# A change to a kernel

A Trainium2 kernel in raw Bass. Each change is traced through the code before it is run; then its result is given, and at the end why.

## The inputs

From the reference program:

~~~python
D_MODEL = 1024
BATCH = 1
SEQ = 2048
DEPTH = 1
DEC_BATCH = 8
DEC_SEQ = 1
PAST_LEN = 16384
PAGE_SIZE = 128
D_MIX = D_MODEL
W_A = D_MIX // 2
H_A = 4
DH_A = W_A // H_A
W_B = D_MIX - W_A
G_B = 4
DG_B = W_B // G_B
CHUNK_B = 128
MLSTM_CHUNK = 128
CONV_W = 4
QK_W = 2 * W_A
D_IN = QK_W + 2 * W_A + 2 * H_A + 2 * W_B
SPLIT_POINTS = (QK_W, QK_W + W_A, QK_W + 2 * W_A, QK_W + 2 * W_A + H_A, QK_W + 2 * W_A + 2 * H_A, QK_W + 2 * W_A + 2 * H_A + W_B)
N_GROUPS = 4
EXPERTS_PER_GROUP = 8
N_EXPERTS = N_GROUPS * EXPERTS_PER_GROUP
TOP_K_IN_GROUP = 2
D_FF_EXPERT = D_MODEL // 2
MOE_BLOCK = 128
PLE_DIM = 256
EPS = 1e-6
kernel_name = 'hymba_mlstm_chunkmlp_hmoe_step'
_drawn_inputs = setup_inputs
def setup_inputs(seed: int = 0) -> dict:
    key = jax.random.key(seed)
    ks = iter(jax.random.split(key, 48))
    def nrm(shape, scale):
        return scale * jax.random.normal(next(ks), shape, jnp.float32)
    def gain(shape):
        return 1.0 + nrm(shape, 0.05)
    f_bias = jnp.linspace(3.0, 6.0, H_A, dtype=jnp.float32)[None, :] + nrm((DEPTH, H_A), 0.1)
    return {
        'x_prompt': nrm((BATCH, SEQ, D_MODEL), 1.0),
        'x_sample': nrm((DEC_BATCH, DEC_SEQ, D_MODEL), 1.0),
        'state_C': nrm((DEPTH, DEC_BATCH, H_A, DH_A, DH_A), 0.3),
        'state_n': nrm((DEPTH, DEC_BATCH, H_A, DH_A), 0.3),
        'state_m': jax.random.uniform(next(ks), (DEPTH, DEC_BATCH, H_A), jnp.float32, -1.0, 2.0),
        'state_conv': nrm((DEPTH, DEC_BATCH, CONV_W - 1, QK_W), 1.0),
        'p_prompt': nrm((DEPTH, BATCH, SEQ, PLE_DIM), 1.0),
        'p_sample': nrm((DEPTH, DEC_BATCH, DEC_SEQ, PLE_DIM), 1.0),
        'norm_mix_g': gain((DEPTH, D_MODEL)),
        'w_in': nrm((DEPTH, D_MODEL, D_IN), D_MODEL ** -0.5),
        'conv_w': nrm((DEPTH, CONV_W, QK_W), CONV_W ** -0.5),
        'conv_b': nrm((DEPTH, QK_W), 0.02),
        'b_igate': nrm((DEPTH, H_A), 0.1),
        'b_fgate': f_bias,
        'hnorm_g': gain((DEPTH, W_A)),
        'vnorm_g': gain((DEPTH, W_B)),
        'w_s': nrm((DEPTH, G_B, CHUNK_B, CHUNK_B), CHUNK_B ** -0.5),
        'b_s': 1.0 + nrm((DEPTH, G_B, CHUNK_B), 0.1),
        'w_out': nrm((DEPTH, D_MIX, D_MODEL), D_MIX ** -0.5),
        'norm_ffn_g': gain((DEPTH, D_MODEL)),
        'router_g_w': nrm((DEPTH, D_MODEL, N_GROUPS), D_MODEL ** -0.5),
        'router_g_b': nrm((DEPTH, N_GROUPS), 0.01),
        'router_e_w': nrm((DEPTH, D_MODEL, N_EXPERTS), D_MODEL ** -0.5),
        'router_e_b': nrm((DEPTH, N_EXPERTS), 0.01),
        'w1': nrm((DEPTH, N_EXPERTS, D_MODEL, D_FF_EXPERT), D_MODEL ** -0.5),
        'w3': nrm((DEPTH, N_EXPERTS, D_MODEL, D_FF_EXPERT), D_MODEL ** -0.5),
        'w2': nrm((DEPTH, N_EXPERTS, D_FF_EXPERT, D_MODEL), D_FF_EXPERT ** -0.5),
        'w_ple': nrm((DEPTH, PLE_DIM, D_MODEL), PLE_DIM ** -0.5),
        'ple_norm_g': gain((DEPTH, D_MODEL)),
        'w_ple_gate': nrm((DEPTH, D_MODEL, D_MODEL), D_MODEL ** -0.5),
        'final_norm_g': gain((D_MODEL,)),
    }
def setup_inputs(seed=0):
    import zlib
    import numpy as np
    out = dict(_drawn_inputs(seed))
    spreads = {}
    factors = {'router_g_b': 8.0, 'router_e_b': 4.867}
    for name, (base, spread) in spreads.items():
        noise = np.random.default_rng([zlib.crc32(name.encode()), seed]).standard_normal(out[name].shape)
        drawn = base * np.exp(spread * noise) if base else spread * noise
        out[name] = __import__('jax').numpy.asarray(drawn.astype(out[name].dtype))
    for name, factor in factors.items():
        out[name] = (out[name] * factor).astype(out[name].dtype)
    return out
~~~

## The kernel

This version passes the check below. Parts that the changes do not touch are left out, as marked.

~~~python
from contextlib import ExitStack
import concourse.bass as bass
from concourse import mybir
F32 = mybir.dt.float32
F32R = mybir.dt.float32r
I32 = mybir.dt.int32
ALU = mybir.AluOpType
ACT = mybir.ActivationFunctionType
AX = mybir.AxisListType.X
P = 128
D = 1024
KD = D // P
SEQ = 2048
NT = SEQ // P
NS = 8
# ... lines 16 to 57 left out
def program(nc, a, o):
    with ExitStack() as whole:
# ... lines 60 to 98 left out
        with ExitStack() as body:
            w_hi += [body.enter_context(nc.sbuf_tensor(f"w_hi{s}", [P, PART], F32R)) for s in range(2, SLOTS)]
            w_lo += [body.enter_context(nc.sbuf_tensor(f"w_lo{s}", [P, PART], F32R)) for s in range(2, SLOTS)]
            with ExitStack() as mix_scope:
# ... lines 103 to 913 left out
                with ExitStack() as two_scope:
# ... lines 915 to 967 left out
                    (route_steps, gv_steps, rstd_h_steps, tok_steps, rank_steps, wst_ready, xr_loaded, ha_loaded,
                     h_stored, hn_stored, v_out, u_in, vb_in, gelu_sq, gelu_w, gelu_in, gelu_tanh, gelu_ready, gv_sq, gv_rstd,
                     vn_ready, z_mm, z_used, mix_ready, mix_tp, mixT_hi_ready, mixT_lo_ready, y_mm, h_ready, h_sq, h_rstd, hn_ready, hn_tp,
                     hnT_ready, log_mm, g_neg, e_diff, e_exp, oh_ready, pos_mm, idx_ready, scattered, prep2_tp, prep2_in, o_hi, o_lo) = [
                         sem(n) for n in (
                             "route_steps gv_steps rstd_h_steps tok_steps rank_steps wst_ready xr_loaded ha_loaded "
                             "h_stored hn_stored v_out u_in vb_in gelu_sq gelu_w gelu_in gelu_tanh gelu_ready gv_sq gv_rstd "
                             "vn_ready z_mm z_used mix_ready mix_tp mixT_hi_ready mixT_lo_ready y_mm h_ready h_sq h_rstd hn_ready hn_tp "
# ... lines 976 to 980 left out
                    def tiles(step, behind={}, within={}):
                        def loop(eng):
                            def run(u, r, r_next, r_last):
                                if u in within:
                                    step(u, r, r_next, r_last, within[u])
                                else:
                                    step(u, r, r_next, r_last)
# ... lines 988 to 1006 left out
                    with nc.Block() as block:
                        @block.sync
                        def _(sp_):
# ... lines 1010 to 1014 left out
                            def keep_hn(u, r):
                                sp_.wait_ge(hn_ready, u + 1)
                                sp_.dma_start(hn_dram[bass.ds(u * P, r), :], hn[0:r, :]).then_inc(hn_stored, 16)
                            def step(u, r, r_next, r_last):
                                if past(u, 0):
                                    keep_hn(u - 1, r_last)
                                if r_next == P:
                                    sp_.wait_ge(vb_mm, u + 2)
                                    load_split_x(sp_, u + 2)
                                if r_next:
                                    sp_.wait_ge(mix_tp, u + 1)
                                    if r_next == NS:
                                        sp_.wait_ge(d_ha_kept, 16)
                                    load_ha(u + 1, r_next)
                                sp_.wait_ge(h_ready, u + 1)
                                if r_next:
                                    load_rows(u + 1, r_next)
# ... lines 1032 to 1083 left out
                                sp_.dma_start(d_o8, s_dram[3]).then_inc(d_tokens, 16)
                                sp_.dma_start(d_g8, a["hnorm_g"][0, :].partition_broadcast(NS)).then_inc(d_tokens, 16)
                            def keep_samples():
                                sp_.wait_ge(d_ha, 1)
                                sp_.dma_start(ha_dram[NT * P:NT * P + NS, :], d_h8).then_inc(d_ha_kept, 16)
                            load_samples()
                            tiles(step, {2: keep_state, 3: keep_m, 4: lambda: keep_c(1), 5: lambda: keep_c(2), 6: lambda: keep_c(3), 7: lambda: keep_c(4),
                                         8: lambda: keep_c(5), 9: lambda: keep_c(6), 10: keep_row, 11: load_heads, 13: keep_samples})(sp_)
                            sp_.wait_ge(d_out, 32)
                            sp_.wait_ge(vn_ready, NTILE)
                            sp_.dma_start(o["v_s"][0].rearrange("b s (h c) -> (b s) h c", h=H), vn[0:NS, :, :]).then_inc(v_out, 16)
                            keep_hn(NT, NS)
                            sp_.wait_ge(h_stored, 16 * NTILE)
                            sp_.wait_ge(hn_stored, 16 * NTILE)
                            sp_.wait_ge(v_out, 16)
                        @block.tensor
                        def _(pe):
                            def project_u(u):
                                pe.wait_ge(x2_loaded, 32 * u + 32)
                                if past(u, 0):
                                    pe.wait_ge(u_in, u)
                                project(pe, A, 0).then_inc(u_mm, 1)
                            def project_vb(u, between=None):
                                if past(u, 0):
                                    pe.wait_ge(vb_in, u)
                                project(pe, B, 1, between=between).then_inc(vb_mm, 1)
                            def chunk_mlp(u):
                                pe.wait_ge(vn_ready, u + 1)
                                if past(u, 1):
                                    pe.wait_ge(idx_ready, u - 1)
                                for g in range(H):
                                    ins = pe.matmul(heads(SS)[:, g, :], wst[:, g, :], vn[:, g, :], start=True, stop=True)
                                ins.then_inc(z_mm, 1)
                            def hn_transposes(u, r, mixed=0):
                                pe.wait_ge(hn_ready, u + 1)
                                pe.wait_ge(mixT_lo_ready, 2 * (u + mixed) + 2)
                                transposes(pe, hn, r).then_inc(hn_tp, 1)
                            def mix_transposes(u, r):
                                pe.wait_ge(mix_ready, u + 1)
                                pe.wait_ge(ha_loaded, 16 * u + 16)
                                if isinstance(u, int) and u == NT:
                                    pe.wait_ge(mixT_lo_ready, 2 * u)
                                elif past(u, 0):
                                    pe.wait_ge(hnT_ready, 2 * u)
                                transposes(pe, mix, r).then_inc(mix_tp, 1)
                            def logits(u, r):
                                pe.wait_ge(hnT_ready, 2 * u + 2)
                                if past(u, 0):
                                    pe.wait_ge(g_neg, u)
                                for k in range(KD):
                                    ins = pe.matmul(LOG[0:r, :], hnT[:, k, 0:r], rw[:, k, :], start=(k == 0), stop=(k == KD - 1))
                                ins.then_inc(log_mm, 1)
                            def out_projection(u, between=None):
                                if past(u, 0):
                                    pe.wait_ge(h_ready, u)
                                for n in range(2):
                                    wh, wl = (b[2 + n][:, :].rearrange("p (k n) -> p k n", k=KD) for b in (w_hi, w_lo))
                                    for k in range(KD):
                                        if not past(u, 0) and k % 2 == 0:
                                            pe.wait_ge(o_lo, n * PIECES + k // 2 + 1)
                                        if n == 0 and k % 4 == 0:
                                            pe.wait_ge(mixT_hi_ready, 2 * u + k // 4 + 1)
                                        pe.matmul(Q[n][:, :], mixT_hi[:, k, :], wh[:, k, :], start=(k == 0), stop=False)
                                        pe.matmul(Q[n][:, :], mixT_hi[:, k, :], wl[:, k, :], start=False, stop=False)
                                    if n == 0:
                                        pe.wait_ge(mixT_lo_ready, 2 * u + 2)
                                    for k in range(KD):
                                        ins = pe.matmul(Q[n][:, :], mixT_lo[:, k, :], wh[:, k, :], start=False, stop=(k == KD - 1))
                                    ins.then_inc(y_mm, 1)
                                    if n == 0 and between:
                                        between()
                            def positions(u, r, z_seen):
                                pe.wait_ge(oh_ready, u + 1)
                                pe.wait_ge(z_used, z_seen)
                                pe.matmul(POS[0:r, :], tri[0:r, 0:r], taken[0:r, :], start=True, stop=False)
                                pe.matmul(POS[0:r, :], ones[:, 0:r], seen[:, :], start=False, stop=True).then_inc(pos_mm, 1)
# ... lines 1160 to 1167 stand in the diff
                                if not past(u, 0):
                                    project_vb(u + 1)
                                    pe.wait_ge(wst_ready, 1)
                                chunk_mlp(u)
                                if past(u, 0):
                                    project_vb(u + 1, lambda: hn_transposes(u - 1, r_last))
                                mix_transposes(u, r)
                                if past(u, 0):
                                    logits(u - 1, r_last)
                                out_projection(u)
                                if past(u, 0):
                                    positions(u - 1, r_last, u + 1)
                            pe.wait_ge(prep2_loaded, 32)
                            for g in range(H):
                                pe.transpose(heads(SS)[:, g, :], wsraw[:, g, :], ident[:, :])
                            pe.transpose(PS[7][:, 0:H], bsr, ident[0:H, 0:H]).then_inc(prep2_tp, 1)
                            pe.wait_ge(small_loaded, 16 * 8)
                            tiles(step)(pe)
                            hn_transposes(NT, NS)
                            logits(NT, NS)
                            pe.wait_ge(idx_ready, NT)
                            positions(NT, NS, NT)
                            pe.wait_ge(idx_ready, NTILE)
                            pe.matmul(POS, ones[:, :], seen[:, :], start=True, stop=True).then_inc(pos_mm, 1)
                        @block.scalar
                        def _(act):
                            def copy(out, in_):
                                return act.activation(out, in_, ACT.Copy)
                            def take_u(u, r, bank=A):
                                act.wait_ge(u_mm, u + 1)
                                if past(u, 0):
                                    act.wait_ge(gelu_ready, u)
                                copy(uv[0:r, 0, :], bank[0:r, :]).then_inc(u_in, 1)
                            def take_vb(u, r, bank=B):
                                act.wait_ge(vb_mm, u + 1)
                                copy(uv[0:r, 1, :], bank[0:r, :]).then_inc(vb_in, 1)
                            def mix_halves(u, r):
                                act.wait_ge(mix_tp, u + 1)
                                if past(u, 0):
                                    act.wait_ge(y_mm, 2 * u)
                                for half in range(2):
                                    copy(mixT_hi[:, 4 * half:4 * half + 4, 0:r], heads(T[half])[:, :, 0:r]).then_inc(mixT_hi_ready, 1)
                            def hn_halves(u, r):
                                act.wait_ge(hn_tp, u + 1)
                                if past(u, 0):
                                    act.wait_ge(log_mm, u)
                                for half in range(2):
                                    copy(hnT[:, 4 * half:4 * half + 4, 0:r], heads(T[half])[:, :, 0:r]).then_inc(hnT_ready, 1)
                            def gelu_t(u, r):
                                act.wait_ge(gelu_in, u + 1)
                                act.activation(gt[0:r, :, :], ge[0:r, :, :], ACT.Tanh, scale=GELU_C).then_inc(gelu_tanh, 1)
                            def v_squares(u, r):
                                act.wait_ge(gelu_ready, u + 1)
                                for h in range(H):
                                    ins = act.activation(junk[0:r, h * P:(h + 1) * P], ge[0:r, 1, h * P:(h + 1) * P], ACT.Square,
                                                         accum_out=stat[0:r, 16 + h:17 + h])
                                ins.then_inc(gv_sq, 1)
                            def square_h(u, r):
                                act.wait_ge(h_ready, u + 1)
                                act.activation(junk[0:r, :], h_sb[0:r, :], ACT.Square, accum_out=stat[0:r, 8:9]).then_inc(h_sq, 1)
                            def routing_exps(u, r):
                                act.wait_ge(g_neg, u + 1)
                                act.activation(rs[0:r, 4:8], lg[0:r, 0:NG], ACT.Exp, bias=rs[0:r, 0:1], accum_out=rs[0:r, 1:2])
                                act.wait_ge(e_diff, u + 1)
                                act.activation(rs[0:r, 9:10], rs[0:r, 8:9], ACT.Exp).then_inc(e_exp, 1)
                            def step(u, r, r_next, r_last):
                                if r_next:
                                    take_u(u + 1, r_next)
                                    if past(u, 0):
                                        hn_halves(u - 1, r_last)
                                    else:
                                        out_hi(act, 5)
                                        out_hi(act, 6)
# ... lines 1241 to 1255 stand in the diff
                            copy(wsraw[:, :, :], heads(SS)).then_inc(prep2_in, 1)
                            copy(bst[:, :], PS[7][:, 0:H]).then_inc(prep2_in, 1)
                            out_hi(act, 0)
                            gelu_t(0, P)
                            out_hi(act, 1)
                            out_hi(act, 2)
                            v_squares(0, P)
                            out_hi(act, 3)
                            out_hi(act, 4)
                            def sample_gates():
                                act.wait_ge(d_gate, 1)
                                act.activation(G(8), G(7), ACT.Exp, scale=-1.0).then_inc(d_act, 1)
                                act.wait_ge(d_act, 1)
                                act.activation(G(8), G(8), ACT.Ln, bias=1.0).then_inc(d_act, 1)
                            def sample_exps():
                                act.wait_ge(d_mt, 1)
                                act.activation(G(11, 3), G(11, 3), ACT.Exp).then_inc(d_act, 1)
                            def sample_squares():
                                act.wait_ge(d_tokens, 48)
                                for h in range(H):
                                    act.activation((d_q, d_k, d_prod, d_kw)[h][0:NS, :], d_h8[:, h * P:(h + 1) * P], ACT.Square, accum_out=G(20 + h)[0:NS])
                                act.activation(d_o8, d_o8, ACT.Tanh, scale=0.5).then_inc(d_act, 1)
                            tiles(step, {0: sample_gates, 1: sample_exps, 12: sample_squares})(act)
                            hn_halves(NT, NS)
                            routing_exps(NT, NS)
                        @block.vector
                        def _(dve):
                            TT, TS, STT = dve.tensor_tensor, dve.tensor_scalar, dve.scalar_tensor_tensor
                            def norm_h(u, r):
                                dve.wait_ge(h_rstd, u + 1)
                                if past(u, 0):
                                    dve.wait_ge(hn_stored, 16 * u)
                                    dve.wait_ge(hn_tp, u)
                                STT(hn[0:r, :], h_sb[0:r, :], stat[0:r, 9:10], gffn_b[0:r, :], ALU.mult, ALU.mult).then_inc(hn_ready, 1)
                            def mlp_out(u, r):
                                if past(u, 0):
                                    dve.wait_ge(mix_tp, u)
                                if r == P:
                                    dve.wait_ge(z_mm, u + 1)
                                    TT(zz[:, :, :], heads(SS), bst[:, :].unsqueeze(2).to_broadcast([P, H, P]), ALU.add).then_inc(z_used, 1)
                                    dve.wait_ge(z_used, u + 1)
                                else:
                                    dve.wait_ge(vn_ready, u + 1)
                                    for n, (src, op) in enumerate(((vn, ALU.mult), (zz, ALU.add))):
                                        TT(zz[0:r, :, :], src[0:r, :, :], first_s[:, n, :].unsqueeze(2).to_broadcast([r, H, P]), op).then_inc(z_used, 1)
                                        dve.wait_ge(z_used, u + n + 1)
                                STT(mix[0:r, 512:], ge[0:r, 0, :], 0.5, zz[0:r, :, :].rearrange("p h n -> p (h n)"), ALU.mult, ALU.mult).then_inc(mix_ready, 1)
                            def mix_rest(u, r):
                                for half in range(2):
                                    dve.wait_ge(mixT_hi_ready, 2 * u + half + 1)
                                    TT(mixT_lo[:, 4 * half:4 * half + 4, 0:r], heads(T[half])[:, :, 0:r],
                                       mixT_hi[:, 4 * half:4 * half + 4, 0:r].bitcast(F32), ALU.subtract).then_inc(mixT_lo_ready, 1)
                            def gelu_w3(u, r):
                                dve.wait_ge(gelu_w, u + 1)
                                TT(ge[0:r, :, :], ge[0:r, :, :], uv[0:r, :, :], ALU.mult).then_inc(gelu_in, 1)
                            def gelu(u, r):
                                dve.wait_ge(gelu_tanh, u + 1)
                                STT(ge[0:r, :, :], gt[0:r, :, :], 1.0, uv[0:r, :, :], ALU.add, ALU.mult).then_inc(gelu_ready, 1)
                            def norm_v(u, r):
                                dve.wait_ge(gv_rstd, u + 1)
                                if past(u, 0):
                                    dve.wait_ge(z_mm, u)
                                for g in range(H):
                                    ins = STT(vn[0:r, g, :], ge[0:r, 1, g * P:(g + 1) * P], stat[0:r, 20 + g:21 + g], vng_b[0:r, g * P:(g + 1) * P],
                                              ALU.mult, ALU.mult)
                                ins.then_inc(vn_ready, 1)
                            def residual(u, r):
                                dve.wait_ge(xr_loaded, 16 * u + 16)
                                if past(u, 0):
                                    dve.wait_ge(h_stored, 16 * u)
                                for n in range(2):
                                    dve.wait_ge(y_mm, 2 * u + n + 1)
                                    ins = TT(h_sb[0:r, n * 512:(n + 1) * 512], Q[n][0:r, :], xr_sb[0:r, n * 512:(n + 1) * 512], ALU.add)
                                ins.then_inc(h_ready, 1)
                            def route_1(u, r):
# ... lines 1331 to 1346 left out
                                st.settle()
                                st.do(TS(rt[0:r, 0, 0:NG], rt[0:r, 0, 0:NG], -BIG, None, ALU.add))
                                st.settle()
                                e8 = lambda ap: ap.rearrange("p (g e) -> p g e", g=NG)
                                st.do(TT(e8(rt[0:r, 1, :]), e8(e), rt[0:r, 0, 0:NG].unsqueeze(2).to_broadcast([r, NG, EPG]), ALU.add))
                                st.settle()
                                for n in range(2):
                                    top, head = rs[0:r, 10 + n:11 + n], rs[0:r, 12 + n:13 + n]
                                    logit = rt[0:r, 1 + n, :]
                                    onehot = (rt[0:r, 4, :], rt[0:r, 5, :])[n]
                                    st.do(dve.tensor_reduce(top, logit, AX, ALU.max))
                                    st.settle()
                                    st.do(STT(rt[0:r, 3, :], logit, top, rank32[0:r, :], ALU.is_equal, ALU.mult))
                                    st.settle()
                                    st.do(dve.tensor_reduce(head, rt[0:r, 3, :], AX, ALU.max))
                                    st.settle()
                                    st.do(TS(onehot, rt[0:r, 3, :], head, None, ALU.is_equal))
                                    st.settle()
                                    if n == 0:
                                        st.do(STT(rt[0:r, 2, :], onehot, -BIG, logit, ALU.mult, ALU.add))
                                        st.settle()
                                TT(rs[0:r, 8:9], rs[0:r, 11:12], rs[0:r, 10:11], ALU.subtract).then_inc(e_diff, 1)
                                st.do(dve.tensor_copy(lead[0:r, :, bass.ds(u, 1)].rearrange("p w a -> p (w a)"), rs[0:r, 12:14]))
                                TT(taken[0:r, :], rt[0:r, 4, :], rt[0:r, 5, :], ALU.add).then_inc(oh_ready, 1)
                                dve.wait_ge(e_exp, u + 1)
                                st.do(dve.reciprocal(rs[0:r, 14:15], rs[0:r, 1:2]))
                                st.do(TS(rs[0:r, 15:16], rs[0:r, 9:10], 1.0, None, ALU.add))
                                st.settle()
                                st.do(dve.reciprocal(rs[0:r, 16:17], rs[0:r, 15:16]))
                                st.settle()
                                return st
                            def route_2(u, r, st):
                                st.do(TT(rs[0:r, 17:18], rs[0:r, 16:17], rs[0:r, 14:15], ALU.mult))
                                st.settle()
                                st.do(TT(rs[0:r, 18:19], rs[0:r, 17:18], rs[0:r, 9:10], ALU.mult))
                                st.settle()
                                st.do(dve.tensor_copy(wtok[0:r, :, bass.ds(u, 1)].rearrange("p w a -> p (w a)"), rs[0:r, 17:19]))
                                dve.wait_ge(pos_mm, u + 1)
                                st.do(TT(rt[0:r, 3, :], POS[0:r, :], ecap[0:r, :], ALU.add))
                                st.settle()
                                for n in range(2):
                                    st.do(dve.tensor_tensor_reduce(rt[0:r, 1 + n, :], rt[0:r, 4 + n, :], rt[0:r, 3, :], 1.0, 0.0,
                                                                   ALU.mult, ALU.add, rs[0:r, 20 + n:21 + n]))
                                st.settle()
                                if not isinstance(u, int) or u > 0:
                                    dve.wait_ge(scattered, 32 * u)
                                st.do(dve.tensor_copy(place[0:r, :, bass.ds(u, 1)].rearrange("p w a -> p (w a)"), rs[0:r, 20:22]))
                                st.do(TT(seen[0:r, :], seen[0:r, :], taken[0:r, :], ALU.add))
                                st.settle()
                                dve.tensor_copy(idx[0:r, :], rs[0:r, 20:22]).then_inc(idx_ready, 1)
                                st.end()
                            def sample_c(c):
                                rows_ = slice(c * VC, (c + 1) * VC)
                                C = d_c[c % 2]
                                dve.wait_ge(d_state, 1)
                                if c:
                                    dve.wait_ge(d_c_steps, 3 * c)
                                TT(d_tmp, d_k.unsqueeze(1).to_broadcast([P, VC, P]), d_wv[:, rows_].unsqueeze(2).to_broadcast([P, VC, P]),
                                   ALU.mult).then_inc(d_c_steps, 1)
                                dve.wait_ge(d_c_loaded, 16 * c + 16)
                                dve.wait_ge(d_c_steps, 3 * c + 1)
                                STT(C, C, G(11), d_tmp, ALU.mult, ALU.add).then_inc(d_c_new, 1)
                                dve.wait_ge(d_c_new, c + 1)
                                TT(d_tmp, C, d_q.unsqueeze(1).to_broadcast([P, VC, P]), ALU.mult).then_inc(d_c_steps, 1)
                                dve.wait_ge(d_c_steps, 3 * c + 2)
                                dve.tensor_reduce(d_num[:, rows_], d_tmp, AX, ALU.add).then_inc(d_c_steps, 1)
                                if c == CHUNKS - 1:
                                    dve.wait_ge(d_norm, 1)
                                    dve.wait_ge(d_c_steps, 3 * CHUNKS)
                                    TS(d_row, d_num, G(18), None, ALU.mult).then_inc(d_h, 1)
                            def step(u, r, r_next, r_last, sample=None):
                                if r_next:
                                    if past(u, 0):
                                        norm_h(u - 1, r_last)
                                    mlp_out(u, r)
                                    if not past(u, 0):
# ... lines 1423 to 1432 stand in the diff
                                    out_lo(dve, 6)
                                    out_lo(dve, 7)
                                if r_next:
# ... lines 1436 to 1442 stand in the diff
                            gelu_w3(0, P)
                            out_lo(dve, 0)
                            gelu(0, P)
                            out_lo(dve, 1)
                            out_lo(dve, 2)
                            norm_v(0, P)
                            out_lo(dve, 3)
                            out_lo(dve, 4)
                            dve.wait_ge(prep2_in, 2)
# ... lines 1452 to 1458 stand in the diff
                            TS(blk[:, 0, :], POS, float(P - 1), None, ALU.add).then_inc(rank_steps, 1)
                            tl(1)
                            TS(blk[:, 1, :], blk[:, 0, :], 7, None, ALU.arith_shift_right).then_inc(rank_steps, 1)
                            tl(2)
                            TS(rt[:, 0, :], blk[:, 1, :], 1.0, None, ALU.max).then_inc(rank_steps, 1)
                            tl(3)
                            dve.tensor_tensor_scan(rt[:, 1, :], ones[:, 0:NE], rt[:, 0, :], 0.0, ALU.mult, ALU.add).then_inc(rank_steps, 1)
                            tl(4)
                            TT(rt[:, 2, :], rt[:, 1, :], rt[:, 0, :], ALU.subtract).then_inc(rank_steps, 1)
                            tl(5)
                            dve.tensor_copy(blk[:, 0, :], rt[:, 2, :]).then_inc(rank_steps, 1)
                            dve.tensor_copy(blk[:, 1, :], rt[:, 1, :]).then_inc(rank_steps, 1)
                            STT(rt[:, 3, :], rt[:, 2, :], float(P), ecap[:, :], ALU.mult, ALU.subtract).then_inc(rank_steps, 1)
                            tl(8)
                            k0 = 8
                            hot = uv[:, :, :].rearrange("p a n -> p (a n)")[:, 0:NTILE * NE].rearrange("p (t e) -> p t e", e=NE)
                            for w in range(2):
                                TT(hot, lead[:, w, :].unsqueeze(2).to_broadcast([P, NTILE, NE]),
                                   rank32[:, :].unsqueeze(1).to_broadcast([P, NTILE, NE]), ALU.is_equal).then_inc(rank_steps, 1)
                                tl(k0 + 1)
                                TT(hot, hot, rt[:, 3, :].unsqueeze(1).to_broadcast([P, NTILE, NE]), ALU.mult).then_inc(rank_steps, 1)
                                tl(k0 + 2)
                                dve.tensor_reduce(rowbase[:, w, :], hot, AX, ALU.add).then_inc(rank_steps, 1)
                                k0 += 3
                                tl(k0)
                            STT(yrow[:, :, :], rowbase[:, :, :], float(P), place[:, :, :], ALU.add, ALU.add).then_inc(rank_steps, 1)
                            tl(15)
                        @block.gpsimd
                        def _(pool):
                            def gelu_squares(u, r, between=None):
                                hold(pool, vb_in, u + 1)
                                hold(pool, u_in, u + 1)
                                if past(u, 0):
                                    hold(pool, mix_ready, u)
                                pool.tensor_tensor(ge[0:r, :, :], uv[0:r, :, :], uv[0:r, :, :], ALU.mult).then_inc(gelu_sq, 1)
                                hold(pool, gelu_sq, u + 1)
                                pool.tensor_scalar(ge[0:r, :, :], ge[0:r, :, :], GELU_A, 1.0, ALU.mult, ALU.add).then_inc(gelu_w, 1)
                                if between:
                                    between()
                                rstd(pool, r, 16, 20, H, 4 * P, gv_sq, u + 1, gv_rstd, gv_steps, 2 * u, post=0.5)
                            def rstd_h(u, r):
                                rstd(pool, r, 8, 9, 1, D, h_sq, u + 1, h_rstd, rstd_h_steps, u)
                            def scatter(u, r):
                                hold(pool, idx_ready, u + 1)
                                if past(u, 0):
                                    hold(pool, tok_steps, u)
                                for w in range(2):
                                    pool.indirect_dma_start(out=list_dram, out_offset=bass.IndirectOffsetOnAxis(ap=idx[0:r, w:w + 1], axis=0),
                                                            in_=tok[0:r, :], in_offset=None).then_inc(scattered, 16)
                            def next_tokens(u):
                                hold(pool, scattered, 32 * u + 32)
                                pool.tensor_scalar(tok[:, :], tok[:, :], float(P), None, ALU.add).then_inc(tok_steps, 1)
                            n = [0]
                            def do(ins):
                                ins.then_inc(d_steps, 1)
                                n[0] += 1
                            def settle():
                                hold(pool, d_steps, n[0])
                            TT = lambda out, a0, a1, op: pool.tensor_tensor(out, a0, a1, op)
                            TS = lambda out, a0, s0, s1_, op0, op1=None: (pool.tensor_scalar(out, a0, s0, s1_, op0, op1) if op1 else
                                                                        pool.tensor_scalar(out, a0, s0, None, op0))
                            def add_up(out, x):
                                w = P // 2
                                while w:
                                    do(TT(x[:, :, 0:w] if w > 1 else out, x[:, :, 0:w], x[:, :, w:2 * w], ALU.add))
                                    settle()
                                    w //= 2
                            def sample_abs():
                                hold(pool, d_loaded, 16 * 9)
                                do(TS(G(9), G(1), -1.0, None, ALU.mult))
                                settle()
                                TS(G(7), G(1), G(9), None, ALU.max).then_inc(d_gate, 1)
                            def sample_maxima():
                                hold(pool, d_act, 2)
                                do(TS(G(9), G(1), 0.0, None, ALU.min))
# ... lines 1534 to 1583 left out
                            def step(u, r, r_next, r_last, sample=None):
                                if past(u, 0):
                                    rstd_h(u - 1, r_last)
# ... lines 1587 to 1593 left out
                                if r_next:
                                    gelu_squares(u + 1, r_next, between)
# ... lines 1596 to 2094 left out
~~~

## The check

Each version is built for the chip and then run in the instruction-level simulator with its race detector on. The run must end, and the outputs must be finite and agree with the reference within bounds. A version can fail by a data race, a semaphore race, a deadlock, NaN or inf, wrong values, a read of memory that it has not written, or a refusal by the build. The simulator fills memory that was never written with NaN and refuses most reads of bytes that still belong to an earlier tile.

## Change 1, to the kernel above

~~~diff
--- before.py
+++ after.py
@@ -1160,8 +1160,8 @@
                             def step(u, r, r_next, r_last):
                                 if not r_next:
                                     mix_transposes(u, r)
-                                    hn_transposes(u - 1, r_last, mixed=1)
-                                    out_projection(u, lambda: logits(u - 1, r_last))
+                                    out_projection(u, lambda: hn_transposes(u - 1, r_last, mixed=1))
+                                    logits(u - 1, r_last)
                                     positions(u - 1, r_last, NT)
                                     return
                                 project_u(u + 1)
@@ -1241,15 +1241,20 @@
                                     take_vb(u + 1, r_next)
                                 if not past(u, 0):
                                     out_hi(act, 7)
-                                mix_halves(u, r)
+                                if r_next:
+                                    mix_halves(u, r)
+                                else:
+                                    hn_halves(u - 1, r_last)
                                 if not r_next:
-                                    hn_halves(u - 1, r_last)
+                                    square_h(u, r)
                                 if past(u, 0):
                                     routing_exps(u - 1, r_last)
                                 if r_next:
                                     gelu_t(u + 1, r_next)
                                     v_squares(u + 1, r_next)
-                                square_h(u, r)
+                                    if r_next == NS:
+                                        mix_halves(u + 1, r_next)
+                                    square_h(u, r)
                             take_u(0, P, T[0])
                             take_vb(0, P, T[1])
                             act.wait_ge(prep2_tp, 1)
@@ -1423,10 +1428,11 @@
                                         out_lo(dve, 5)
                                     if sample:
                                         sample()
-                                else:
-                                    mlp_out(u, r)
+                                mix_rest(u, r)
+                                if not r_next:
                                     norm_h(u - 1, r_last)
-                                mix_rest(u, r)
+                                    dve.wait_ge(hn_ready, u)
+                                    residual(u, r)
                                 if past(u, 0):
                                     st = route_1(u - 1, r_last)
                                 else:
@@ -1436,7 +1442,11 @@
                                     gelu_w3(u + 1, r_next)
                                     gelu(u + 1, r_next)
                                     norm_v(u + 1, r_next)
-                                residual(u, r)
+                                    if r_next == NS:
+                                        mlp_out(u + 1, r_next)
+                                    residual(u, r)
+                                else:
+                                    norm_h(u, r)
                                 if past(u, 0):
                                     route_2(u - 1, r_last, st)
                             dve.wait_ge(small_loaded, 16 * 8)
@@ -1452,7 +1462,6 @@
                             tiles(step, within={3: lambda: sample_c(0), 4: lambda: sample_c(1), 5: lambda: sample_c(2), 6: lambda: sample_c(3),
                                                 7: lambda: sample_c(4), 8: lambda: sample_c(5), 9: lambda: sample_c(6),
                                                 10: lambda: sample_c(7)})(dve)
-                            norm_h(NT, NS)
                             route_2(NT, NS, route_1(NT, NS))
                             dve.wait_ge(pos_mm, NTILE + 1)
                             tl = lambda k: dve.wait_ge(rank_steps, k)
~~~

### Trace

1. The diff, hunk by hunk.
- Hunk 1, PE, last step (u = NT = 16, r = 8, r_last = 128): `hn_transposes(15, mixed=1)` becomes the `between` of `out_projection(16)`, and `logits(15)` follows it. Touches T, Q, LOG, `hn_tp`, `log_mm`, `y_mm`.
- Hunk 2, ACT: `mix_halves(16)` moves into step 15, ahead of `square_h(15)`. The last step becomes `hn_halves(15)`, `square_h(16)`, `routing_exps(15)`. Touches T, `mixT_hi`, `hnT`, `junk`, `stat[:, 8:9]`, `rs`.
- Hunk 3, DVE last step: `mlp_out(16)` leaves. `mix_rest(16)` comes first, then `norm_h(15)`, a wait on `hn_ready` 16 and `residual(16)`. Touches `mixT_lo`, `hn`, `h_sb`, Q.
- Hunk 4, DVE: `mlp_out(16)` runs in step 15 before `residual(15)`. `norm_h(16)` runs in step 16 before `route_2(15)`.
- Hunk 5: the trailing `norm_h(NT, NS)` is removed.

2. Trips 0 to 14 have r_next = 128. `mix_rest` still follows the `if r_next` block and `residual` still follows `norm_v`. ACT keeps `mix_halves`, `routing_exps`, `gelu_t`, `v_squares`, `square_h`. Only steps 15 and 16 differ. Every function still runs once per tile, so the totals are unchanged. The bodies of `tiles`, `past`, `load_ha`, `load_rows`, `rstd` and the middle of the pool step are left out.

3. New ACT order, step 15: `take_u(16)`, `hn_halves(14)`, `take_vb(16)`, `mix_halves(15)`, `routing_exps(14)`, `gelu_t(16)`, `v_squares(16)`, `mix_halves(16)`, `square_h(15)`.
New DVE order, step 15: `norm_h(14)`, `mlp_out(15)`, `mix_rest(15)`, `route_1(14)`, `gelu_w3(16)`, `gelu(16)`, `norm_v(16)`, `mlp_out(16)`, `residual(15)`, `route_2(14)`.

4. Can `mix_halves(16)` ahead of `square_h(15)` close a cycle? It waits for `mix_tp` 17 and `y_mm` 32.
- `y_mm` 32 comes from `out_projection(15)`, which needs `h_ready` 15, `mixT_hi_ready` 32 and `mixT_lo_ready` 32, all produced earlier in both lists.
- `mix_tp` 17 comes from `mix_transposes(16)`. PE first passes `positions(14, 128, 16)`, needing `oh_ready` 15 (`route_1(14)`) and `z_used` 16 (`mlp_out(15)`).
- It then needs `mix_ready` 17 from `mlp_out(16)`, which waits for `mix_tp` 16 and `vn_ready` 17. `norm_v(16)` needs `gv_rstd` 17, from `gelu_squares(16)` after `v_squares(16)`, which precedes `mix_halves(16)`.
- It needs `ha_loaded` 272. SP issues `load_ha(16, 8)` after `mix_tp` 16 and `d_ha_kept` 16, before `sp_.wait_ge(h_ready, u + 1)`. `keep_samples` sits at index 13.
None of these waits on `h_sq` 16. No cycle in step 15.

5. Step 16 by hand. Pool runs `rstd_h(15)` on `h_sq` 16, giving `h_rstd` 16.
- DVE `mix_rest(16)` needs `mixT_hi_ready` 33, 34 and gives `mixT_lo_ready` 34. `norm_h(15)` needs `h_rstd` 16, `hn_stored` 240, `hn_tp` 15 and gives `hn_ready` 16.
- PE finishes n = 0 (`y_mm` 33), runs `hn_transposes(15)` on `hn_ready` 16 and `mixT_lo_ready` 2·16+2 = 34, then n = 1 (`y_mm` 34).
- `residual(16)` needs `xr_loaded` 272, `h_stored` 256, `y_mm` 34 and gives `h_ready` 17.
- ACT `hn_halves(15)` needs `hn_tp` 16, `log_mm` 15. `square_h(16)` needs `h_ready` 17. `routing_exps(15)` needs `g_neg` 16 from `route_1(15)`, which follows `logits(15)` on `hnT_ready` 32.
- `norm_h(16)` needs `h_rstd` 17, from a pool call `rstd_h(16)` in left-out lines. If `scatter(15)` precedes that call, it holds on `idx_ready` 16, which `route_2(15)` gives only after `norm_h(16)`, and that is a cycle. The deciding pool lines 1587 to 1593 and after 1596 are left out.

6. T banks. `mix_transposes(16)` waits `mixT_lo_ready` 32, after `mix_rest(15)`. `hn_halves(14)` precedes `mix_halves(15)` on ACT, and `logits(14)` waited `hnT_ready` 30. `hn_transposes(15)` waits `mixT_lo_ready` 34, which implies `mixT_hi_ready` 34. The trailing `hn_transposes(16)` follows `logits(15)` and its wait on `hnT_ready` 32, so `hn_halves(15)` has finished reading.

7. `mlp_out(16)` rewrites `zz[0:8]` and `mix[0:8, 512:]`. The wait on `mix_tp` 16 implies `mix_ready` 16, the last reader of `zz`. Its read of `ge[0:8, 0]` is covered by `vn_ready` 17, downstream of `gelu_ready` 17. Its `z_used` increments now land near `pe.wait_ge(z_used, 16)`, but they come in order from DVE alone, behind `dve.wait_ge(z_used, 16)` in `mlp_out(15)`, so the sixteenth increment is unique.

8. `h_sb` and `hn`. `residual(16)` overwrites `h_sb[0:8]`. `norm_h(15)` is closed by `dve.wait_ge(hn_ready, u)`, `square_h(15)` through `h_rstd` 16, the store by `h_stored` 256. `norm_h(16)` waits `hn_stored` 256 and `hn_tp` 16 before writing `hn`. Q[0] and Q[1] are rewritten only after `h_ready` 16.

9. `junk` on ACT. `v_squares(16)` writes `junk[0:8, 0:512]` and increments `gv_sq` on the last instruction. `square_h(15)` writes `junk[0:128, :]`. Before the change the two were adjacent, and `h_ready` 16 came after `norm_v(16)`, which waited `gv_rstd` 17. That chain still holds, since `residual(15)` still follows `norm_v(16)`. `square_h(16)` against `square_h(15)`: `h_ready` 17 follows `norm_h(15)` on `h_rstd` 16. Ordered.

10. `stat[:, 8:10]`. `square_h(16)` writes column 8 after `h_ready` 17, so after pool's read for tile 15. Column 9 for tile 16 is written after `h_sq` 17, so after `hn_ready` 16.

11. LOG and `lg`. `logits(15)` waits `g_neg` 15. The trailing `logits(16)` waits `g_neg` 16 and `hnT_ready` 34. Tile 16's `hn_ready` now arrives before `route_2(15)`, but `route_1(16)` still follows `route_2(15)` on DVE. `hn_halves(16)` waits `log_mm` 16 before overwriting `hnT`.

12. POS. `positions(15, 128, 16)` waits `oh_ready` 16, raised in `route_1(15)` after `route_2(14)`. The trailing `positions(16)` sits behind `idx_ready` 16. Does `logits(16)`, now able to start before `route_2(15)` reads POS, share its bank? Before the change `hn_ready` 17 followed `route_2(15)`, which kept the two apart. Now the PE write of `LOG[0:8]` can overlap the DVE read `POS[0:128]`, and `hn_transposes(16)` can too. The Trainium skill, page "PSUM — Partial Sum Buffer", states that two engines on one bank and quadrant collide even on disjoint columns. In middle trips `logits(u)` needs `hn_ready` u+1 from `norm_h(u)`, which follows `route_2(u-1)`, so this overlap is new. The bank assignment of LOG, POS and SS is left out. The printed waits tie POS to SS (`z_used`, `idx_ready`) and tie LOG only to `g_neg`.

13. Weighing. No printed line shows a missing order or a cycle. Two places rest on unseen lines: the pool's order of `rstd_h(16)` against `scatter(15)`, which could deadlock, and the bank of LOG against POS, which could race. On the printed code the riskiest new access is `residual(16)` writing `h_sb` directly after `norm_h(15)` reads it, closed by `dve.wait_ge(hn_ready, u)`. The forecast is a pass, with low confidence, the pool order being the larger exposure.

Verdict before the run: it passes the check (chance of passing: 50 in 100).

### Result

The version passed the check.

## Why change 1 passed

A near version failed with a data race:

~~~text
RaceCondition: Single-core race (core 0)
WRITE(h_sb) without proper synchronization with prior op READ(h_sb) which is DVE instruction #2079, but this WRITE is only synchronized with DVE instructions through #2078.
[cut]
~~~

From that version to this one:

~~~diff
--- before.py
+++ after.py
@@ -1432,5 +1432,5 @@
                                 if not r_next:
                                     norm_h(u - 1, r_last)
-                                if not r_next:
+                                    dve.wait_ge(hn_ready, u)
                                     residual(u, r)
                                 if past(u, 0):
~~~

The riskiest spot is DVE's last step: `norm_h(15)` reads `h_sb[0:128]`, then `residual(16)` writes `h_sb[0:8, 0:512]` after `y_mm` 33.

Before the change, PE ran `hn_transposes(15)`, with its wait on `hn_ready` 16, ahead of `out_projection(16)`, so `y_mm` 33 implied that the read had finished. Middle trips keep that order. A second chain also held: `route_1(15)` stood between the read and the write and waited for `e_exp` 16, which ACT raises after `hn_halves(15)` and its wait on `hn_tp` 16. The change moves `residual(16)` ahead of `route_1(15)`, and moves the transposes into `between`, after the `n == 0` increment. Now only `y_mm` 34 implies `hn_ready` 16, and `y_mm` 33 covers DVE's work only up to `mixT_lo_ready` 34. The added `dve.wait_ge(hn_ready, u)` restores the order, since the STT of `norm_h(15)` itself raises `hn_ready` to 16.

The near version lacks that line. Its message reports a WRITE of `h_sb` against READ #2079, synchronized only through #2078. The STT of `norm_h` is the only printed DVE read of `h_sb`, the adds of `residual` are the only printed writes, and the wait is the only difference between the two versions. The numbers fit this: #2079 as the STT of `norm_h(15)`, #2078 as the second subtract of `mix_rest(16)` just before it, and the write as the first add of `residual(16)`.

The rule comes from the message: a write after a read on DVE needs a semaphore chain or an explicit drain, and program order does not count. The Trainium skill, page "VectorE: DVE Perf Modes", measures stale data for same-engine read-after-write and says nothing on write-after-read. Harm on a chip without the wait: not run.

The trace in hindsight. Step 8 decided it, and step 13 named the same access and `dve.wait_ge(hn_ready, u)`. The trace did not show why the wait became necessary: `y_mm` 33 no longer follows `hn_ready` 16, and `route_1(15)` no longer stands between the read and the write.

Steps 4 and 5 rested on left-out pool lines, and step 12 on the unprinted banks of LOG and POS. The pass settles both for the simulator: no cycle of `scatter(15)` with `rstd_h(16)` occurred, and no race of `logits(16)` or `hn_transposes(16)` against the POS read in `route_2(15)` was reported. The chip is not run.

To carry over. When a PE call that waits on a DVE semaphore moves behind an increment that DVE later waits for, recheck which DVE read-then-write pairs that round trip ordered. Test each half of the write against its own count.
